# A change to a kernel

A Trainium2 kernel in raw Bass. Each change is traced through the code before it is run; then its result is given, and at the end why.

## The inputs

From the reference program:

~~~python
D_MODEL = 1024
BATCH = 1
SEQ = 256
DEPTH = 1
GRID_W = 64
CTX_LEN = 256
N_MOD = 6
NORM_EPS = 1e-6
MIX_WIDTH = D_MODEL
RET_HEADS = 4
RET_WIDTH = MIX_WIDTH // 2
RET_DV = RET_WIDTH // RET_HEADS
RET_DK = RET_DV // 2
RET_CHUNK = 128
DIFF_HEADS = 4
DIFF_WIDTH = MIX_WIDTH - RET_WIDTH
DIFF_DV = DIFF_WIDTH // DIFF_HEADS
DIFF_D = DIFF_DV // 2
Q_BLOCK = 128
ROPE_DIM = RET_DK
ROPE_BASE = 10000.0
RET_QK_COLS = RET_HEADS * RET_DK
IN_SPLITS = (RET_QK_COLS, 2 * RET_QK_COLS, 2 * RET_QK_COLS + RET_WIDTH, 2 * RET_QK_COLS + 2 * RET_WIDTH, 2 * RET_QK_COLS + 2 * RET_WIDTH + DIFF_WIDTH, 2 * RET_QK_COLS + 2 * RET_WIDTH + 2 * DIFF_WIDTH)
IN_COLS = 2 * RET_QK_COLS + 2 * RET_WIDTH + 3 * DIFF_WIDTH
PEER_HEADS = 8
PEER_NKEYS = 128
PEER_N_EXPERTS = PEER_NKEYS * PEER_NKEYS
PEER_QDIM = 256
PEER_HALF = PEER_QDIM // 2
PEER_TOPK = 16
PEER_BLOCK = 128
D_PLE = 256
D_MIX = 2 * D_MODEL
GM_WIDTH = D_MIX // 2
GM_HEADS = 8
GM_HEAD_DIM = GM_WIDTH // GM_HEADS
def setup_inputs(seed=0):
    out = dict(first_inputs(seed))
    for name, value in second_inputs(seed + 1).items():
        if name != "x":
            out[name + "_2"] = value
    return out
def setup_inputs(seed=0):
    import zlib
    import numpy as np
    out = dict(_drawn_inputs(seed))
    spreads = {}
    factors = {'norm1_g': 8.0,
     'norm2_g': 8.0,
     'ret_norm_g': 8.0,
     'diff_qk_norm_g': 8.0,
     'diff_lambda': 5.666,
     'diff_norm_g': 31.422,
     'peer_w_query': 3.233,
     'peer_sub_keys': 3.243,
     'peer_u': 3.617,
     'peer_v': 3.233,
     'gm_ln_g_2': 91.11,
     'gm_ln_b_2': 200.0,
     'conv_b_2': 29.878,
     'ple_norm_2': 200.0,
     'ple_b_gate_2': 200.0,
     'ffn1_norm_2': 8.0,
     'mix_norm_2': 4.573,
     'gm_b_s_2': 28.2,
     'gm_out_norm_2': 8.0,
     'dt_bias_2': 3.046,
     'a_log_2': 4.511,
     'd_skip_2': 52.971,
     'ssm_norm_2': 8.0,
     'ffn2_norm_2': 8.0,
     'p_2': 2.884,
     'ple_w_gate_2': 4.152,
     'ple_w_proj_2': 2.893}
    for name, (base, spread) in spreads.items():
        noise = np.random.default_rng([zlib.crc32(name.encode()), seed]).standard_normal(out[name].shape)
        drawn = base * np.exp(spread * noise) if base else spread * noise
        out[name] = __import__('jax').numpy.asarray(drawn.astype(out[name].dtype))
    for name, factor in factors.items():
        out[name] = (out[name] * factor).astype(out[name].dtype)
    return out
~~~

## The kernel

This version passes the check below. Parts that the changes do not touch are left out, as marked.

~~~python
from contextlib import ExitStack
import numpy as np
import concourse.bass as bass
from concourse import mybir
F32 = mybir.dt.float32
F32R = mybir.dt.float32r
BF16 = mybir.dt.bfloat16
U32 = mybir.dt.uint32
ALU = mybir.AluOpType
ACT = mybir.ActivationFunctionType
AXX = mybir.AxisListType.X
MUL, ADD, SUB, MAX, MIN, EQ = ALU.mult, ALU.add, ALU.subtract, ALU.max, ALU.min, ALU.is_equal
EPS = 1e-6
# ... lines 14 to 30 left out
    at, out = 0, {}
# ... lines 32 to 41 left out
    def wait_ge(self, sem, value):
        if self.passed.get(sem.name, 0) < value:
            self.passed[sem.name] = value
            self.e.wait_ge(sem, value)
# ... lines 46 to 48 left out
    def did(self, ins, sem=None):
        sem = self.own if sem is None else sem
        self.given[sem.name] = self.given.get(sem.name, 0) + 1
        self.prev = (sem, self.given[sem.name])
        return ins.then_inc(sem, 1)
def bc(ap, axis, n):
    a = ap.unsqueeze(axis)
    shape = list(a.shape)
    shape[axis] = n
    return a.broadcast_to(shape)
U_FRONT, U_OUT1, U_QUERY, U_PEER = 0, 40, 48, 64
U_FFN1, U_XBC, U_IN2, U_OUT2, U_FFN2, U_PLEP, U_PLEG, U_END = 320, 386, 398, 422, 438, 504, 506, 514
# ... lines 61 to 76 left out
    gate = base if c == 0 else base + 4 + 6 * (c - 1)
# ... lines 78 to 157 left out
GATE2 = range(40, 48)
# ... lines 159 to 164 left out
    at, u = {}, 0
# ... lines 166 to 172 left out
        before = HALF_OF["win", 0, 2] if n < NMOD + 4 else at["mod", n - 4]
# ... lines 174 to 201 left out
    bank = win_bank(p, i)
# ... lines 203 to 241 left out
SIDE += [[] for _ in range(40 - len(SIDE))]
# ... lines 243 to 252 stand in the diff
    with ExitStack() as es:
        def sb(name, *shape, dt=F32):
            return es.enter_context(nc.sbuf_tensor(name, [128, *shape], dt))
        def sem(name):
            return es.enter_context(nc.semaphore(name))
        PB = [es.enter_context(nc.psum_tensor(f"pb{i}", [128, 512], F32)) for i in range(8)]
# ... lines 259 to 261 left out
        HX = sb("HX", 2, 8, 256, dt=F32R)
# ... lines 263 to 267 left out
        crow_keep = nc.dram_tensor("crow_keep", (1024,), F32).ap()
        gate_keep = nc.dram_tensor("gate_keep", (2 * 1024,), F32).ap()
        acs_keep = nc.dram_tensor("acs_keep", (16 * 256,), F32).ap()
        modT = sb("modT", 48, 2)
        sm = sb("sm", 64)
        fsc = sb("fsc", 3, 256)
# ... lines 274 to 277 left out
        def row(name):
            return rows[:, ROFF[name][0]:ROFF[name][1]]
        ident = col("ident")
# ... lines 281 to 301 left out
        s_hi, s_lov, s_lop, s_used, s_keys = (sem("s_hi"), sem("s_lov"), sem("s_lop"), sem("s_used"),
# ... lines 303 to 310 stand in the diff
        s_sp, s_spa, s_lam, s_lama = sem("s_sp"), sem("s_spa"), sem("s_lam"), sem("s_lama")
        s_rawm = [sem(f"s_rawm{i}") for i in range(5)]
# ... lines 313 to 318 left out
        s_sc, s_mx, s_ex, s_aa, s_at, s_atc, s_av = (sem("s_sc"), sem("s_mx"), sem("s_ex"), sem("s_aa"),
# ... lines 320 to 338 stand in the diff
        s_R, s_dec, s_dexp, s_mt, s_yh, s_y = (sem("s_R"), sem("s_dec"), sem("s_dexp"), sem("s_mt"), sem("s_yh"),
# ... lines 340 to 343 left out
        s_gt, s_sg2, s_prh, s_pr, s_prt, s_pev, s_fin = (
            sem("s_gt"), sem("s_sg2"), sem("s_prh"), sem("s_pr"), sem("s_prt"), sem("s_pev"), sem("s_fin"))
# ... lines 346 to 352 left out
        def used(u):
            return ORD[u] + 1
# ... lines 355 to 392 left out
        sa, sb_, sc = sm[:, 8:24], sm[:, 24:40], sm[:, 40:56]
        lam, nlam = sm[:, 57:58], sm[:, 62:63]
        rs = sm[:, 58:62]
# ... lines 396 to 401 stand in the diff
        mod_raw = [msk[:, h, :] for h in range(4)] + [x[:, 0, :]]
        crow2 = x[:, 1, :]
        G1 = sc[:, 0:16].rearrange("p (k j) -> p k j", j=2)
        G2 = sa[:, 0:8]
# ... lines 406 to 420 left out
        gate = pjx[:, 0, 2048:3072]
        yo1 = pj(1, 0, 512)
# ... lines 423 to 426 left out
        S = a5.get(16, 128)
# ... lines 428 to 430 left out
        scr3 = qTf[:, 3072:3584]
        scaled4 = fsc[:, 0:2, :].rearrange("p a (b t) -> p (a b) t", b=2)
# ... lines 433 to 466 left out
        gT = dgn[0:8, 0, :]
# ... lines 468 to 480 left out
        f_sg = a7.get(2, 512)
        f_full = a7.get(512)
        f_mid = WR
        BK = [(4, 5), (6, 7)]
# ... lines 485 to 488 left out
        xbT = a8.get(12, 260)
# ... lines 490 to 499 left out
        acT = a8.get(2, 128)
# ... lines 501 to 506 left out
        lnst = a8.get(16)
# ... lines 508 to 515 left out
        gt = a9.get(2, 1024)
        big2 = a9.get(2048)
        pT = a9.get(2, 256)
# ... lines 519 to 525 stand in the diff
            return ap.rearrange("p (h d) -> p h d", d=128)
        def ol(k, i):
            return [HC[:, s_, (k + 4) % 8, i * 128:(i + 1) * 128] for s_ in range(2)]
        def hl(k, i):
            return [HX[:, s_, k, i * 128:(i + 1) * 128] for s_ in range(2)]
# ... lines 531 to 534 left out
        def block_of(n):
# ... lines 536 to 543 left out
            H_ = cat[k // 8]
# ... lines 545 to 558 stand in the diff
            for first, banks in ((TB_Y, (4, 5, 6, 7)), (TB_U, (6, 7)), (TB_RET, (4, 5)),
# ... lines 560 to 566 left out
        def sync_program(e):
            e.dma_start(cols[:, :], cols_d).then_inc(s_cols, 16)
            e.dma_start(crow_ctx, crow_d[1024:2048].partition_broadcast(128)).then_inc(s_crow, 16)
            e.dma_start(crow, crow_d[0:1024].partition_broadcast(128)).then_inc(s_crow, 16)
            for n in range(n_chunks):
# ... lines 572 to 575 left out
                if n == 6:
                    e.dma_start(rows[:, :], rows_d.partition_broadcast(128)).then_inc(s_rows, 16)
                if n == 10:
                    e.dma_start(dist, dist_d.rearrange("p (a b) -> p a b", a=4)).then_inc(s_dist, 16)
                if n == 11:
                    e.wait_ge(s_c2, 3)
                    e.dma_start(crow_keep.rearrange("(p d) -> p d", p=1), crow[0:1, :]).then_inc(s_ckeep, 16)
# ... lines 583 to 585 left out
                if n == U_QUERY // 2 + 4:
                    e.wait_ge(s_res, result(N_PEER, 1, 1))
                    e.dma_start(x_keep, x[:, :, :].rearrange("p i d -> p (i d)")).then_inc(s_xkeep, 16)
                if n == PEER_V[44] // 2:
                    e.wait_ge(*summed(GATE2[7]))
                    e.dma_start(x[:, :, :].rearrange("p i d -> p (i d)"), x_keep).then_inc(s_xback, 16)
                for m in MOD_ISSUE.get(n, []):
                    place, times = mod_slot(m)
                    if m < NMOD + 4:
                        e.wait_ge(*summed(7))
                        e.wait_ge(s_std, 2)
# ... lines 597 to 603 stand in the diff
                if n >= NRAW:
# ... lines 605 to 607 left out
            for i in range(2):
                for hf in range(2):
                    s_ = slice(hf * 512, (hf + 1) * 512)
                    e.wait_ge(s_fin, 2 * i + hf + 1)
                    e.dma_start(out_d[i * 128:(i + 1) * 128, s_], gt[:, i, s_]).then_inc(s_out, 16)
            e.wait_ge(s_out, 64)
        def tensor_program(e):
            t = Engine(e, s_used)
            def mm(o, l, r, start, stop):
                return e.matmul(o, l, r, start=start, stop=stop, skip_group_check=True)
# ... lines 618 to 681 left out
            for name, n, *more in FRONT:
# ... lines 683 to 764 left out
                elif name == "dblocks":
# ... lines 766 to 768 left out
                    for k in range(4):
                        if k == 3:
                            t.wait_ge(s_gcp, 1)
# ... lines 772 to 779 left out
            def last_four(us, banks, lhs, j, after=None):
                for n in range(4):
                    ins = tok_half(us[n], 0, banks, lambda i: lhs(n, i), False, n == 3)
                    if after is not None:
# ... lines 784 to 802 stand in the diff
                        beside(k)
                def rows_(k, i):
                    t.wait_ge(*done(k))
                    return lhs(k, i)
                for k in range(nk - 4):
                    for i in range(2):
                        ins = tok_half(u0 + k, i, banks, lambda i: rows_(k, i), k == 0, False)
                    t.did(ins, s_used)
                    after(k)
                if middle is not None:
                    middle()
                last_four([u0 + nk - 4 + n for n in range(4)], banks, lambda n, i: rows_(nk - 4 + n, i), j,
                          lambda n: after(nk - 4 + n))
# ... lines 816 to 822 left out
            def feat_half(u, out, j=None):
                wv = parts(u, "p (k n) -> p k n", k=8)
# ... lines 825 to 834 stand in the diff
                if c >= 2:
# ... lines 836 to 888 left out
            for c in range(64):
# ... lines 890 to 897 left out
                if c < 62:
                    for m in range(2):
                        for i in range(2):
                            ins = tok_half(PEER_V[c] + m, i, [0, 1, 2, 3], lambda i: weighed(c, m, i), c == m == 0, False)
                        t.did(ins, s_used)
# ... lines 903 to 909 stand in the diff
                    return [f_mid[:, c % 2, s_, a_:a_ + 128] for s_ in range(2)]
                def gate_up(c):
                    if c > 1:
                        t.wait_ge(s_ml, n0 + c - 1)
                    at = ffn_at(base, c)
                    for p in range(2):
# ... lines 916 to 921 stand in the diff
                        gate_up(c + 1)
                    if c < 9:
                        for m in range(2):
# ... lines 925 to 927 left out
                            t.did(ins, s_used)
# ... lines 929 to 935 stand in the diff
                for m in range(2):
# ... lines 937 to 942 stand in the diff
                            ins = mm3(PB[6][:, i * 16:(i + 1) * 16], hl(k, i), [dtp[:, s_, k, :] for s_ in range(2)],
                                      k == 0, k == 7)
                    t.did(ins, s_dt)
                if c == 3:
                    t.wait_ge(s_dta, 1)
# ... lines 948 to 950 left out
                if c == 5:
                    t.wait_ge(s_acs, 1)
# ... lines 953 to 955 left out
            def beside(name, n):
                if name == "xt":
                    t.wait_ge(s_cv, n + 1)
                    t.wait_ge(s_xb, 6)
                    if n == 3:
                        t.wait_ge(s_act, 1)
# ... lines 962 to 976 left out
                elif name == "heads":
                    t.wait_ge(s_mt, n // 4 + 1)
                    t.wait_ge(s_xdt, 2)
                    if n == 0:
                        t.wait_ge(s_cbs, 1)
# ... lines 982 to 984 left out
                    for h in range(n, n + 4):
# ... lines 986 to 990 left out
                        mm(yb1, mt[:, r, 2, j, :], xdt[:, 0, hs], True, False)
                        ins = mm(yb1, mt[:, r, 1, j, :], xdt[:, 1, hs], False, True)
# ... lines 993 to 999 stand in the diff
                            t.wait_ge(s_um, hb + 1)
# ... lines 1001 to 1004 left out
                elif name == "ubt":
                    t.wait_ge(s_un, 2)
                    t.wait_ge(s_xs, 8)
# ... lines 1008 to 1012 left out
            for gi in range(6):
                b0 = 2 * (gi % 2)
                for hh in range(4):
# ... lines 1016 to 1018 left out
                    if gi >= 2:
                        t.wait_ge(s_uvz, 2 * gi - 2)
# ... lines 1021 to 1027 left out
            t.wait_ge(s_uvz, 12)
# ... lines 1029 to 1034 left out
            for i in (1, 0):
                for k in range(2):
                    ins = tok_half(U_PLEP + k, i, [4, 5, 6, 7],
# ... lines 1038 to 1046 stand in the diff
            def act(out, in_, func, scale=1.0, bias=None, acc=None, sig=None, free=False):
                if not free:
                    a.settle()
                kw = {} if bias is None else {"bias": bias}
                if acc is not None:
                    kw["accum_out"] = acc
                a.did(e.activation(out, in_, func, scale=scale, **kw), sig)
            def ahead(u, only=False):
                nonlocal made
                while made < (ORD[u] + 1 if only else REACH[u]):
                    w = SPLIT[made]
                    a.wait_ge(*landed(w))
                    if made >= NH:
                        a.wait_ge(s_used, made - NH + 1)
                    act(w_hi[:, made % NH, :], raw_half(w), ACT.Copy, sig=s_hi)
                    made += 1
# ... lines 1063 to 1081 left out
            def halves_squared(j, i, scr_):
                for hf in range(2):
                    a.wait_ge(s_res, result(j, i, hf))
# ... lines 1085 to 1134 stand in the diff
                    act(scr, src[:, i, :], ACT.Square, scale=1.0 / 32, acc=rs[:, 2 * j + i:2 * j + i + 1])
                act(rs[:, 2 * j:2 * j + 2], rs[:, 2 * j:2 * j + 2], ACT.Sqrt, bias=epsc, sig=s_std)
            def qk_rows(n):
                return pj(n, 1536, 2048) if n < 2 else pj(n - 2, 2048, 2560)
            for name, n, *more in FRONT:
# ... lines 1140 to 1192 left out
                elif name == "weigh" and n % 4 == 3:
# ... lines 1194 to 1199 left out
                    for h in range(4):
                        act(sq_junk[i][:, h * 128:(h + 1) * 128], yv[:, i, 512 + h * 128:640 + h * 128], ACT.Square,
                            acc=r16[:, 8 + 4 * i + h:9 + 4 * i + h], sig=s_dsq if h == 3 else None, free=h > 0)
# ... lines 1203 to 1214 left out
                elif name == "rweigh" and n == 3:
                    a.wait_ge(s_ry, 4)
                    for h in range(4):
                        act(sq_junk[1][:, h * 128:(h + 1) * 128], PB[6][:, h * 128:(h + 1) * 128], ACT.Square,
                            acc=r16[:, h:h + 1], sig=s_rsq if h == 3 else None, free=h > 0)
                elif name == "dblocks":
                    a.wait_ge(s_gtn, 1)
# ... lines 1222 to 1228 left out
                    act(r16[:, 0:8], r16[:, 0:8], ACT.Sqrt, sig=s_rs)
# ... lines 1230 to 1236 stand in the diff
                    act(Ss[i][:, 2 * c:2 * c + 2, :].rearrange("p a b -> p (a b)"),
                        PB[6 + c % 2][:, 256 * i:256 * i + 256], ACT.Copy, sig=s_kse)
            for c in range(8):
                for m in range(2):
                    ahead(U_QUERY + 2 * c + m)
                a.wait_ge(s_used, used(U_QUERY + 2 * c + 1))
# ... lines 1243 to 1247 left out
            def gelu(c):
                a.wait_ge(s_used, used(PEER_U[c] + 1))
# ... lines 1250 to 1280 left out
            for c in range(64):
# ... lines 1282 to 1294 left out
                if c == 48:
                    a.wait_ge(s_gtn, 2)
                    act(gT, PB[6][0:8, 0:128], ACT.Copy, sig=s_gcp)
            norm(N_F1, PEER_V[63] + 1, f_scr)
            def ffn(base, n0):
                def gate_up(c):
# ... lines 1301 to 1312 stand in the diff
                    act(f_mid[:, c % 2, 0, :], f_full, ACT.Copy, sig=s_mh)
# ... lines 1314 to 1328 left out
            def activated(m):
                a.wait_ge(s_conv, m + 1)
# ... lines 1331 to 1391 left out
            for gi, (dst, f) in enumerate([(m_v, ACT.Gelu), (m_v, ACT.Gelu), (m_u, ACT.Gelu), (m_u, ACT.Gelu),
                                           (m_z, ACT.Silu), (m_z, ACT.Silu)]):
                for hh in range(4):
# ... lines 1395 to 1405 stand in the diff
                ahead(U_OUT2 + k)
# ... lines 1407 to 1413 left out
            for i in range(2):
                for hf in range(2):
                    o = gt[:, i, hf * 512:(hf + 1) * 512]
                    a.wait_ge(s_gt, 2 * i + hf + 1)
# ... lines 1418 to 1423 left out
        def vector_program(e):
            v = Engine(e, s_v)
            made = 0
            def tt(out, a_, b_, op, sig=None, free=False):
                if not free:
                    v.settle()
                v.did(e.tensor_tensor(out, a_, b_, op), sig)
            def ts(out, a_, c0, c1=None, op0=MUL, op1=None, sig=None):
                v.settle()
                if op1 is None:
                    v.did(e.tensor_scalar(out, a_, c0, None, op0), sig)
                else:
                    v.did(e.tensor_scalar(out, a_, c0, c1, op0, op1), sig)
            def stt(out, a_, s_, b_, op0=MUL, op1=ADD, sig=None, free=False):
                if not free:
                    v.settle()
                v.did(e.scalar_tensor_tensor(out, a_, s_, b_, op0, op1), sig)
            def cp(out, a_, sig=None):
                v.settle()
                v.did(e.tensor_copy(out, a_), sig)
# ... lines 1444 to 1449 left out
            def ahead(u):
                nonlocal made
                while made < REACH[u]:
                    w = SPLIT[made]
                    if w not in LO_POOL:
                        v.wait_ge(s_hi, made + 1)
                        tt(w_lo[:, made % NH, :], raw_half(w), w_hi[:, made % NH, :].bitcast(F32), SUB, sig=s_lov)
                    made += 1
# ... lines 1458 to 1494 left out
            def inverse(j, i):
# ... lines 1496 to 1548 stand in the diff
                    v.wait_ge(*landed(u))
# ... lines 1550 to 1556 left out
            def gains(h):
# ... lines 1558 to 1564 left out
                s_ = slice(2 * h, 2 * h + 2)
# ... lines 1566 to 1711 left out
            def gated(i, gate_, yo):
                v.wait_ge(s_grow, 16 if gate_ is gate else 32)
                for hf in range(2):
                    xx = x[:, i, hf * 512:(hf + 1) * 512]
                    tt(yo, PB[2 * i + hf][:, :], gate_[:, hf * 512:(hf + 1) * 512], MUL)
# ... lines 1717 to 1723 stand in the diff
                    v.settle()
# ... lines 1725 to 1855 left out
            norm(N_F1, PEER_V[63] + 1, lambda i: gated(i, gate5, actb[:, 0, :]))
# ... lines 1857 to 1865 stand in the diff
                    v.wait_ge(s_mh, n0 + c + 1)
                    tt(f_mid[:, c % 2, 1, :], f_full, f_mid[:, c % 2, 0, :].bitcast(F32), SUB, sig=s_ml)
                gate_up(0)
                for c in range(11):
# ... lines 1870 to 1875 left out
                    if n0 and c == 5:
                        v.wait_ge(s_prh, 1)
                        tt(pr[:, 1].rearrange("p k t -> p (k t)"), pT.rearrange("p a b -> p (a b)"),
                           pr[:, 0].rearrange("p k t -> p (k t)").bitcast(F32), SUB, sig=s_pr)
# ... lines 1880 to 1886 stand in the diff
            tt(dtp[:, 1], dtw, dtp[:, 0].bitcast(F32), SUB, sig=s_dw)
# ... lines 1888 to 1894 stand in the diff
            for c in range(6):
# ... lines 1896 to 1909 stand in the diff
                    ts(an, an, -1.0)
                    tt(dta, dt, bc(an, 1, 2), MUL, sig=s_dta)
            def beside(name, n):
                if name == "conv":
                    convolved(n)
                elif name == "cbs":
                    v.wait_ge(s_cb, 1)
                    for k in range(2):
                        s_ = slice(k * 128, (k + 1) * 128)
# ... lines 1919 to 1921 left out
                elif name in ("xdt", "xd"):
                    xv = xs[:, n, :].rearrange("p (h d) -> p h d", d=64)
                    if name == "xdt":
                        v.wait_ge(s_xs, 8)
# ... lines 1926 to 1994 left out
                elif name == "yscale":
                    v.wait_ge(s_ys, 1)
                    rcp(lnst[:, 6:10], lnst[:, 6:10])
                    for i in range(2):
                        for g_ in range(2):
                            s_ = slice(g_ * 512, (g_ + 1) * 512)
# ... lines 2001 to 2010 left out
            def added(i):
                for hf in range(2):
                    xx = x[:, i, hf * 512:(hf + 1) * 512]
# ... lines 2014 to 2019 left out
            v.wait_ge(s_big, 32)
# ... lines 2021 to 2027 stand in the diff
                    v.wait_ge(s_sg2, 2 * i + hf + 1)
                    tt(gt[:, i, s_], gt[:, i, s_], prs[:, s_] if i else PB[4 + hf][:, :], MUL, free=True)
                    tt(x[:, i, s_], x[:, i, s_], gt[:, i, s_], ADD, sig=s_res)
            def scaled_rows(i):
                v.wait_ge(s_std, 2 + 2 * N_END + i + 1)
                rcp(root_[:, i:i + 1], root_[:, i:i + 1])
                for hf in range(2):
                    s_ = slice(hf * 512, (hf + 1) * 512)
                    stt(gt[:, i, s_], x[:, i, s_], root_[:, i:i + 1], big2[:, 1024 + hf * 512:1536 + hf * 512], MUL, MUL,
                        sig=s_fin)
            v.wait_ge(s_t0, N_END + 1)
            gates(0)
            gated_rows(0)
            v.wait_ge(s_used, used(U_PLEG + 7))
# ... lines 2042 to 2045 left out
        def gpsimd_program(e):
            p = Engine(e, s_p)
            made = 0
            def ahead(u):
                nonlocal made
                while made < REACH[u]:
                    w = SPLIT[made]
                    if w in LO_POOL:
                        if w in (U_PEER + 7, U_PEER + 20):
                            p.wait_ge(*LOW[w - 1])
                        p.wait_ge(s_hi, made + 1)
                        p.settle()
# ... lines 2058 to 2087 stand in the diff
            e.dma_start(big2, bigrows_d[2048:4096].partition_broadcast(128)).then_inc(s_big, 16)
            e.dma_start(pT, pT_d.rearrange("p (k t) -> p k t", k=2)).then_inc(s_pt, 16)
# ... lines 2090 to 2183 left out
~~~

## The check

Each version is built for the chip and then run in the instruction-level simulator with its race detector on. The run must end, and the outputs must be finite and agree with the reference within bounds. A version can fail by a data race, a semaphore race, a deadlock, NaN or inf, wrong values, a read of memory that it has not written, or a refusal by the build. The simulator fills memory that was never written with NaN and refuses most reads of bytes that still belong to an earlier tile.

## Change 1, to the kernel above

~~~diff
--- before.py
+++ after.py
@@ -243,10 +243,12 @@
 N_PEER, N_F1, N_MIX, N_F2, N_PLE, N_END = range(6)
 def result(j, i, half):
     return 4 * j + 2 * i + half + 1
-def turned_at(j, i, k):
-    return 16 * j + 8 * i + k + 1
-def bank_turned(j, i, k):
-    return turned_at(j, i, k if i else 7 if j == N_PEER else k // 4 * 4 + 3)
+def turned_at(i, k):
+    return 8 * i + k + 1
+def bank_turned(i, k):
+    return turned_at(i, k if i else 7)
+def both_turned(j, k):
+    return 16 + 8 * (j - 1) + k + 1
 CTX_AT = {0: -256, 1: 256 - 512, 4: 768 - 2048, 5: 1280 - 2560}
 def program(nc, wall, keys_d, cols_d, rows_d, bigrows_d, crow_d, wmod_d, dist_d, x_d, ctx_d, pT_d, gws_d, out_d, n_chunks):
     assert n_chunks * 2 == U_END
@@ -303,8 +305,8 @@
                                               sem("s_keys"))
         s_std = sem("s_std")
         s_tr, s_f, s_fh, s_fl = sem("s_tr"), sem("s_f"), sem("s_fh"), sem("s_fl")
-        s_nd, s_nt, s_nf, s_nh, s_nl, s_eps = (sem("s_nd"), sem("s_nt"), sem("s_nf"), sem("s_nh"), sem("s_nl"),
-                                               sem("s_eps"))
+        s_nd, s_nt, s_nf, s_nh, s_nl = sem("s_nd"), sem("s_nt"), sem("s_nf"), sem("s_nh"), sem("s_nl")
+        s_set = sem("s_set")
         s_t0 = sem("s_t0")
         s_xkeep, s_xback = sem("s_xkeep"), sem("s_xback")
         s_res = sem("s_res")
@@ -320,19 +322,20 @@
                                                      sem("s_at"), sem("s_atc"), sem("s_av"))
         s_rr, s_rv, s_rs, s_ret, s_ycp, s_dn = sem("s_rr"), sem("s_rv"), sem("s_rs"), sem("s_ret"), sem("s_ycp"), sem("s_dn")
         s_dsq = sem("s_dsq")
-        s_gadd, s_gtn, s_gcp, s_gkeep, s_grow, s_ckeep, s_cback = (
-            sem("s_gadd"), sem("s_gtn"), sem("s_gcp"), sem("s_gkeep"), sem("s_grow"), sem("s_ckeep"), sem("s_cback"))
+        s_inv, s_gr = sem("s_inv"), sem("s_gr")
+        s_gadd, s_gtn, s_gcp, s_keep, s_grow, s_ckeep = (sem("s_gadd"), sem("s_gtn"), sem("s_gcp"), sem("s_keep"),
+                                                         sem("s_grow"), sem("s_ckeep"))
         s_qa, s_ks, s_kse = sem("s_qa"), sem("s_ks"), sem("s_kse")
         s_gs, s_ge, s_sel, s_selt, s_selc = (sem("s_gs"), sem("s_ge"), sem("s_sel"), sem("s_selt"),
                                                    sem("s_selc"))
         s_ob, s_oa, s_g, s_gc = sem("s_ob"), sem("s_oa"), sem("s_g"), sem("s_gc")
         s_gelu, s_w, s_wh, s_wl = sem("s_gelu"), sem("s_w"), sem("s_wh"), sem("s_wl")
         s_sg, s_mf, s_mh, s_ml = sem("s_sg"), sem("s_mf"), sem("s_mh"), sem("s_ml")
-        s_zero, s_gwm, s_dwh, s_dw, s_xb, s_dt, s_an, s_dta = (
-            sem("s_zero"), sem("s_gwm"), sem("s_dwh"), sem("s_dw"), sem("s_xb"), sem("s_dt"), sem("s_an"),
+        s_dwh, s_dw, s_xb, s_dt, s_an, s_dta = (
+            sem("s_dwh"), sem("s_dw"), sem("s_xb"), sem("s_dt"), sem("s_an"),
             sem("s_dta"))
-        s_cs, s_acs, s_act, s_ackeep, s_conv0, s_conv, s_cv, s_xt, s_xs, s_cb, s_cbs, s_xdt = (
-            sem("s_cs"), sem("s_acs"), sem("s_act"), sem("s_ackeep"), sem("s_conv0"), sem("s_conv"), sem("s_cv"), sem("s_xt"), sem("s_xs"),
+        s_cs, s_acs, s_act, s_conv0, s_conv, s_cv, s_xt, s_xs, s_cb, s_cbs, s_xdt = (
+            sem("s_cs"), sem("s_acs"), sem("s_act"), sem("s_conv0"), sem("s_conv"), sem("s_cv"), sem("s_xt"), sem("s_xs"),
             sem("s_cb"), sem("s_cbs"), sem("s_xdt"))
         s_uvz, s_vc, s_vsq, s_vv, s_vs, s_v2 = (sem("s_uvz"), sem("s_vc"), sem("s_vsq"), sem("s_vv"),
                                                 sem("s_vs"), sem("s_v2"))
@@ -396,6 +399,7 @@
         epsc = sm[:, 56:57]
         part, root_ = sb_[:, 0:2], sb_[:, 2:4]
         dgn = fsc[:, 2, :].rearrange("p (i t) -> p i t", i=2)
+        inv, ones, half_inv = fsc[:, 0, :], fsc[:, 1, 0:128], sb_[:, 8:10]
         c2 = col("c2")
         c2v = c2.rearrange("p (k j) -> p k j", j=2)
         pm = [PB[6 + b][:, 0:16].rearrange("p (n j) -> p n j", j=2) for b in range(2)]
@@ -519,7 +523,7 @@
         prs = a9.get(1024)
         p_scr = a9.get(512)
         pr = HCf[:, 2048:3072].rearrange("p (s k t) -> p s k t", s=2, k=2)
-        GT_BANK = [0, 1, 6, 7]
+        GT_BANK = [6, 7, 0, 1]
         def heads8(ap):
             return ap.rearrange("p (h d) -> p h d", d=64)
         def heads4(ap):
@@ -545,14 +549,12 @@
             return H_[:, 0, k % 8, :], H_[:, 1, k % 8, :], col("catg")[:, k:k + 1], None
         def norm_gain(j, k):
             return G2[:, k:k + 1] if j == N_PEER else col({N_F1: "f1", N_MIX: "mixn", N_F2: "f2", N_PLE: "plen"}[j])[:, k:k + 1]
-        def turn_banks(j):
-            return [2, 3] if j == N_PLE else [2, 3, 0, 1]
-        def norm_bank(j, i, k):
-            if i == 0 and j == N_PEER:
+        def norm_bank(i, k):
+            if i == 0:
                 return PB[k % 2][:, (k // 2) * 128:(k // 2 + 1) * 128]
-            if i == 0:
-                return PB[k // 4][:, (k % 4) * 128:(k % 4 + 1) * 128]
-            return PB[turn_banks(j)[k % len(turn_banks(j))]][:, 0:128]
+            return PB[[2, 3, 0, 1][k % 4]][:, 0:128]
+        def rows_bank(k):
+            return PB[k // 2][:, (k % 2) * 256:(k % 2) * 256 + 256]
         def norm_half(s_, i, k):
             return HX[:, s_, k, i * 128:(i + 1) * 128]
         def bank_of(n):
@@ -597,7 +599,7 @@
                     elif m == GATE2[0]:
                         e.wait_ge(s_w, 24)
                         e.wait_ge(s_ckeep, 16)
-                        e.dma_start(crow2, crow_keep.partition_broadcast(128)).then_inc(s_cback, 16)
+                        e.dma_start(crow2, crow_keep.partition_broadcast(128)).then_inc(s_rawm[4], 16)
                     else:
                         e.wait_ge(*summed(m - (1 if m in GATE2 else 4)))
                     e.dma_start(mod_raw[place], wmod_d[m - NMOD]).then_inc(s_rawm[place], 16)
@@ -784,19 +786,40 @@
                         after(n)
                 t.did(ins, s_t0)
                 for n in range(4):
-                    if n == 3 and j != N_END:
-                        turn_rows(j, 0)
+                    if n == 3 and j == N_PEER:
+                        turn_normed(0)
+                    if n == 2 and j in (N_F1, N_MIX, N_F2, N_PLE):
+                        t.wait_ge(s_res, result(j, 0, 1))
+                        turn_rows(0, range(4))
                     t.did(tok_half(us[n], 1, banks, lambda i: lhs(n, i), False, n == 3), s_used)
-            def turn_rows(j, i):
-                t.wait_ge(s_res, result(j, i, 1))
-                t.wait_ge(s_nd, 4 + 2 * j + i + 1)
-                n = len(turn_banks(j))
+            def turn_normed(i):
+                t.wait_ge(s_res, result(N_PEER, i, 1))
+                t.wait_ge(s_nd, 4 + i + 1)
                 for k in range(8):
-                    if i and k >= n:
-                        t.wait_ge(s_nl, turned_at(j, 1, k - n))
+                    if i and k >= 4:
+                        t.wait_ge(s_nl, turned_at(1, k - 4))
                     elif i and k >= 2:
-                        t.wait_ge(s_nl, turned_at(j, 0, 7))
-                    t.did(mm(norm_bank(j, i, k), x[:, i, k * 128:(k + 1) * 128], dgn[:, i, :], True, True), s_nt)
+                        t.wait_ge(s_nl, turned_at(0, 7))
+                    t.did(mm(norm_bank(i, k), x[:, i, k * 128:(k + 1) * 128], dgn[:, i, :], True, True), s_nt)
+            def turn_rows(i, ks):
+                for k in ks:
+                    ins = e.transpose(rows_bank(k)[:, i * 128:(i + 1) * 128], x[:, i, k * 128:(k + 1) * 128], ident)
+                    if i:
+                        t.did(ins, s_nt)
+            def turn_rest(j):
+                t.wait_ge(s_res, result(j, 1, 0))
+                turn_rows(1, range(4))
+                t.wait_ge(s_res, result(j, 1, 1))
+                for k in range(4, 8):
+                    turn_rows(0, [k])
+                    turn_rows(1, [k])
+            def inverse_rows(j):
+                t.wait_ge(s_set, 2)
+                t.wait_ge(s_nd, 4 + 2 * j + 2)
+                t.wait_ge(s_nl, both_turned(j, 1))
+                for i in range(2):
+                    ins = mm(PB[0][:, i * 128:(i + 1) * 128], ones, dgn[:, i, :], True, True)
+                t.did(ins, s_inv)
             def tok_major(u0, nk, banks, lhs, done, j, beside=None, middle=None):
                 def after(k):
                     if beside is not None:
@@ -825,10 +848,10 @@
                 t.wait_ge(*LOW[u])
                 for k in range(8):
                     if j is not None:
-                        t.wait_ge(s_nl, turned_at(j, 1, k))
+                        t.wait_ge(s_nl, both_turned(j, k) if j else turned_at(1, k))
                     ins = mm3(out, [v_[:, k, :] for v_ in wv], [HX[:, s_, k, :] for s_ in range(2)], k == 0, k == 7)
                 t.did(ins, s_used)
-            turn_rows(N_PEER, 1)
+            turn_normed(1)
             def key_scores(c):
                 t.wait_ge(s_keys, 16)
                 t.wait_ge(s_qa, c + 1)
@@ -903,7 +926,7 @@
             last_four([PEER_V[62], PEER_V[62] + 1, PEER_V[63], PEER_V[63] + 1], [0, 1, 2, 3],
                       lambda n, i: weighed(62 + n // 2, n % 2, i), N_F1)
             def ffn(base, j, n0):
-                turn_rows(j, 1)
+                turn_rest(j)
                 def mids(c, m, i):
                     t.wait_ge(s_ml, n0 + c + 1)
                     a_ = m * 256 + i * 128
@@ -916,6 +939,8 @@
                         for m in range(2):
                             feat_half(at[p] + m, PB[BK[c % 2][p]][:, m * 256:(m + 1) * 256],
                                       j if c == p == m == 0 else None)
+                        if c == p == 0:
+                            inverse_rows(j)
                 gate_up(0)
                 for c in range(11):
                     if c < 10:
@@ -929,7 +954,7 @@
                 last_four([base + 62 + n for n in range(4)], [0, 1, 2, 3],
                           lambda n, i: mids(9 + n // 2, n % 2, i), j + 1)
             ffn(U_FFN1, N_F1, 0)
-            turn_rows(N_MIX, 1)
+            turn_rest(N_MIX)
             for c in range(6):
                 if c >= 2:
                     t.wait_ge(s_xb, c - 1)
@@ -937,6 +962,7 @@
                     feat_half(U_XBC + 2 * c + m, PB[4 + c % 2][:, m * 256:(m + 1) * 256],
                               N_MIX if c == m == 0 else None)
                 if c == 0:
+                    inverse_rows(N_MIX)
                     t.wait_ge(s_dw, 1)
                     for i in range(2):
                         for k in range(8):
@@ -993,7 +1019,7 @@
                     t.did(ins, s_yh)
                 elif name == "gm":
                     t.wait_ge(s_v2, 2)
-                    t.wait_ge(s_gwm, 1)
+                    t.wait_ge(s_set, 4)
                     t.wait_ge(s_y, 2)
                     for hb in range(2):
                         if n:
@@ -1038,9 +1064,13 @@
                                    lambda i: [pr[:, s_, k, i * 128:(i + 1) * 128] for s_ in range(2)], k == 0, k == 1)
                     if i == 0 or k == 1:
                         t.did(ins, s_prt if i else s_used)
-            turn_rows(N_PLE, 1)
+            turn_rest(N_PLE)
             t.wait_ge(s_pev, 2)
-            tok_major(U_PLEG, 8, GT_BANK, hl, lambda k: (s_nl, turned_at(N_PLE, 1, k)), N_END)
+            def ple_rows(k, i):
+                if i:
+                    t.wait_ge(s_nl, both_turned(N_PLE, max(k, 3)))
+                return hl(k, i)
+            tok_major(U_PLEG, 8, GT_BANK, ple_rows, lambda k: (s_nl, both_turned(N_PLE, k)), N_END)
         def scalar_program(e):
             a = Engine(e, s_a)
             made = 0
@@ -1085,50 +1115,50 @@
                     act(scr_, x[:, i, hf * 512:(hf + 1) * 512], ACT.Square, scale=1.0 / 32,
                         acc=rs[:, 2 * i + hf:2 * i + hf + 1])
                     if hf == 0:
-                        a.wait_ge(s_eps, 1)
+                        a.wait_ge(s_set, 1)
                         act(part[:, i:i + 1], rs[:, 2 * i:2 * i + 1], ACT.Identity, bias=epsc)
             def squares(j, i, scr_):
                 halves_squared(j, i, scr_)
                 act(root_[:, i:i + 1], rs[:, 2 * i + 1:2 * i + 2], ACT.Sqrt, bias=part[:, i:i + 1], sig=s_std)
-            def highs(j, i, ks=range(8)):
+            def normed_highs(i, ks):
                 for k in ks:
-                    if j == N_PEER:
-                        if k % 2:
-                            a.wait_ge(s_nt, bank_turned(j, i, k))
-                            if 8 * i + k >= 4:
-                                a.wait_ge(s_nl, 8 * i + k - 3)
-                            act(scaled4[:, k % 4, :], norm_bank(j, i, k), ACT.Identity, scale=G2[:, k:k + 1],
-                                bias=modT[:, 24 + k, 0:1])
-                        else:
-                            a.wait_ge(s_nf, 4 * i + k // 2 + 1)
-                        act(norm_half(0, i, k), scaled4[:, k % 4, :], ACT.Copy, sig=s_nh)
+                    if k % 2:
+                        a.wait_ge(s_nt, bank_turned(i, k))
+                        if 8 * i + k >= 4:
+                            a.wait_ge(s_nl, 8 * i + k - 3)
+                        act(scaled4[:, k % 4, :], norm_bank(i, k), ACT.Identity, scale=G2[:, k:k + 1],
+                            bias=modT[:, 24 + k, 0:1])
                     else:
-                        a.wait_ge(s_nt, bank_turned(j, i, k))
-                        act(norm_half(0, i, k), norm_bank(j, i, k), ACT.Copy, scale=norm_gain(j, k), sig=s_nh,
-                            free=True)
-            def norm(j, last, scr_):
-                squares(j, 0, scr_)
+                        a.wait_ge(s_nf, 4 * i + k // 2 + 1)
+                    act(norm_half(0, i, k), scaled4[:, k % 4, :], ACT.Copy, sig=s_nh)
+            def normed(last, scr_):
+                squares(N_PEER, 0, scr_)
                 ahead(last - 2)
                 ahead(last - 1)
-                if j == N_PEER:
-                    highs(j, 0, range(2))
-                    squares(j, 1, scr_)
-                    highs(j, 0, range(2, 8))
-                else:
-                    highs(j, 0)
-                    squares(j, 1, scr_)
+                normed_highs(0, range(2))
+                squares(N_PEER, 1, scr_)
+                normed_highs(0, range(2, 8))
+                ahead(last)
+                normed_highs(1, range(8))
+            def norm(j, last, scr_):
+                ahead(last - 2)
+                ahead(last - 1)
+                squares(j, 0, scr_)
                 ahead(last)
                 if j == N_PLE:
                     a.wait_ge(s_prt, 1)
                     for hf in range(2):
                         act(prs[:, hf * 512:(hf + 1) * 512], PB[6 + hf][:, :], ACT.Copy, sig=s_pev)
-                highs(j, 1)
+                for k in range(8):
+                    a.wait_ge(s_nt, both_turned(j, k // 2 * 2 + 1))
+                    act(HX[:, 0, k, :], rows_bank(k), ACT.Copy, scale=norm_gain(j, k), sig=s_nh, free=True)
+                squares(j, 1, scr_)
             a.wait_ge(s_cols, 16)
             act(c2, c2, ACT.Silu, sig=s_c2)
             a.wait_ge(s_crow, 32)
             for r in (crow_ctx, crow):
                 act(r, r, ACT.Silu, sig=s_c2)
-            a.wait_ge(s_eps, 1)
+            a.wait_ge(s_set, 1)
             for j, (src, here) in enumerate(((x, s_x), (ctx, s_ctx))):
                 a.wait_ge(here, 16)
                 for i in range(2):
@@ -1230,7 +1260,7 @@
             for k in range(4):
                 high(TB_RET + k)
             ahead(U_OUT1 + 4)
-            norm(N_PEER, U_OUT1 + 7, scr3)
+            normed(U_OUT1 + 7, scr3)
             def scores_out(c):
                 a.wait_ge(s_ks, c + 1)
                 for i in range(2):
@@ -1301,12 +1331,10 @@
                     at = ffn_at(base, c)
                     for m in range(2):
                         ahead(at[0] + m)
-                    a.wait_ge(s_used, used(at[0] + 1))
-                    if c > 1:
-                        a.wait_ge(s_ml, n0 + c - 1)
-                    act(f_sg[:, c % 2, :], PB[BK[c % 2][0]][:, :], ACT.Silu, sig=s_sg)
                     for m in range(2):
                         ahead(at[1] + m)
+                    a.wait_ge(s_gr, n0 + c + 1)
+                    act(f_sg[:, c % 2, :], f_sg[:, c % 2, :], ACT.Silu, sig=s_sg)
                     a.wait_ge(s_mf, n0 + c + 1)
                     if c > 1:
                         a.wait_ge(s_used, used(ffn_at(base, c - 2)[2] + 1))
@@ -1395,11 +1423,12 @@
                     ahead(U_IN2 + 4 * gi + hh)
                     if hh == 3:
                         a.wait_ge(s_used, used(U_IN2 + 4 * gi + 3))
+                        a.wait_ge(s_nd, 4 + 2 * N_MIX + 2)
                         if gi == 4:
                             a.wait_ge(s_dec, 2)
                         for i in range(2):
                             act(dst[:, i, (gi % 2) * 512:(gi % 2 + 1) * 512], PB[2 * (gi % 2) + i][:, :], f,
-                                acc=lnst[:, 10 + 2 * i + gi:11 + 2 * i + gi] if gi < 2 else None, sig=s_uvz)
+                                scale=root_[:, i:i + 1], acc=lnst[:, 10 + 2 * i + gi:11 + 2 * i + gi] if gi < 2 else None, sig=s_uvz)
                     for step in SIDE[4 * gi + hh]:
                         beside(*step)
             for k in range(13):
@@ -1496,53 +1525,56 @@
                 v.wait_ge(s_std, 2 + 2 * j + i + 1)
                 rcp(root_[:, i:i + 1], root_[:, i:i + 1])
                 ts(dgn[:, i, :], ident, root_[:, i:i + 1], sig=s_nd)
-            def norm_lows(j, i, ks):
+            def normed_lows(i, ks):
                 def difference(k):
-                    v.wait_ge(s_nh, turned_at(j, i, k))
+                    v.wait_ge(s_nh, turned_at(i, k))
                     tt(norm_half(1, i, k), scaled4[:, k % 4, :], norm_half(0, i, k).bitcast(F32), SUB, sig=s_nl, free=True)
                 for k in ks:
-                    if j == N_PEER:
-                        if k % 2 == 0:
-                            v.wait_ge(s_nt, bank_turned(j, i, k))
-                            ts(scaled4[:, k % 4, :], norm_bank(j, i, k), G2[:, k:k + 1], modT[:, 24 + k, 0:1], MUL, ADD,
-                               sig=s_nf)
-                        if k > ks[0]:
-                            difference(k - 1)
-                    else:
-                        v.wait_ge(s_nh, bank_turned(j, i, k))
-                        stt(norm_half(1, i, k), norm_bank(j, i, k), norm_gain(j, k), norm_half(0, i, k).bitcast(F32), MUL,
-                            SUB, sig=s_nl, free=True)
-                if j == N_PEER:
-                    difference(ks[-1])
+                    if k % 2 == 0:
+                        v.wait_ge(s_nt, bank_turned(i, k))
+                        ts(scaled4[:, k % 4, :], norm_bank(i, k), G2[:, k:k + 1], modT[:, 24 + k, 0:1], MUL, ADD, sig=s_nf)
+                    if k > ks[0]:
+                        difference(k - 1)
+                difference(ks[-1])
+            def normed(last, add):
+                v.wait_ge(s_t0, N_PEER + 1)
+                add(0)
+                inverse(N_PEER, 0)
+                ahead(last - 2)
+                ahead(last - 1)
+                normed_lows(0, range(2))
+                v.wait_ge(s_used, used(last))
+                add(1)
+                normed_lows(0, range(2, 4))
+                inverse(N_PEER, 1)
+                normed_lows(0, range(4, 8))
+                normed_lows(1, range(8))
             def norm(j, last, add):
                 v.wait_ge(s_t0, j + 1)
                 add(0)
-                inverse(j, 0)
                 ahead(last - 2)
                 ahead(last - 1)
-                if j == N_PEER:
-                    norm_lows(j, 0, range(2))
-                    v.wait_ge(s_used, used(last))
-                    add(1)
-                    norm_lows(j, 0, range(2, 4))
-                    inverse(j, 1)
-                    norm_lows(j, 0, range(4, 8))
-                else:
-                    norm_lows(j, 0, range(4))
-                    v.wait_ge(s_used, used(last))
-                    add(1)
-                    norm_lows(j, 0, range(4, 8))
-                    inverse(j, 1)
-                norm_lows(j, 1, range(8))
+                v.wait_ge(s_used, used(last))
+                add(1)
+                for k in range(8):
+                    v.wait_ge(s_nh, both_turned(j, k))
+                    stt(HX[:, 1, k, :], rows_bank(k), norm_gain(j, k), HX[:, 0, k, :].bitcast(F32), MUL, SUB, sig=s_nl,
+                        free=True)
+                ahead(last)
+                for i in range(2):
+                    inverse(j, i)
+                ts(half_inv, root_, 0.5)
+            def inverse_rows(n):
+                v.wait_ge(s_inv, n + 1)
+                cp(inv, PB[0][:, 0:256])
             def mod_block(n):
                 c_ = crow
                 if n >= NMOD:
                     place, times = mod_slot(n)
                     w = mod_raw[place]
+                    if n >= GATE2[0]:
+                        times, c_ = times + 1, crow2
                     v.wait_ge(s_rawm[place], 16 * times + 16)
-                    if n >= GATE2[0]:
-                        v.wait_ge(s_cback, 16)
-                        c_ = crow2
                 else:
                     u = HALF_OF["mod", n]
                     w = raw_half(u)
@@ -1717,7 +1749,7 @@
                     tt(xx, xx, yo, ADD, sig=s_res)
             turn(TB_RET, 4)
             ahead(U_OUT1 + 4)
-            norm(N_PEER, U_OUT1 + 7, lambda i: gated(i, gate, yo1))
+            normed(U_OUT1 + 7, lambda i: gated(i, gate, yo1))
             def top16(jobs):
                 for half_ in range(2):
                     c_ = slice(8 * half_, 8 * half_ + 8)
@@ -1857,9 +1889,15 @@
             def ffn(base, n0):
                 def gate_up(c):
                     at = ffn_at(base, c)
-                    for p in range(2):
-                        for m in range(2):
-                            ahead(at[p] + m)
+                    for m in range(2):
+                        ahead(at[0] + m)
+                    if c == 0:
+                        inverse_rows(2 if n0 else 0)
+                    v.wait_ge(s_used, used(at[0] + 1))
+                    tt(f_sg[:, c % 2, :].rearrange("p (m t) -> p m t", m=2),
+                       PB[BK[c % 2][0]][:, :].rearrange("p (m t) -> p m t", m=2), bc(inv, 1, 2), MUL, sig=s_gr)
+                    for m in range(2):
+                        ahead(at[1] + m)
                     v.wait_ge(s_sg, n0 + c + 1)
                     v.wait_ge(s_used, used(at[1] + 1))
                     tt(f_full, f_sg[:, c % 2, :], PB[BK[c % 2][1]][:, :], MUL, sig=s_mf)
@@ -1880,7 +1918,7 @@
             def halved(i):
                 for hf in range(2):
                     xx = x[:, i, hf * 512:(hf + 1) * 512]
-                    stt(xx, PB[2 * i + hf][:, :], 0.5, xx, MUL, ADD, sig=s_res, free=True)
+                    stt(xx, PB[2 * i + hf][:, :], half_inv[:, i:i + 1], xx, MUL, ADD, sig=s_res, free=True)
             ffn(U_FFN1, 0)
             norm(N_MIX, U_FFN1 + 65, halved)
             v.wait_ge(s_dwh, 1)
@@ -1888,7 +1926,7 @@
             cw = col("convw").rearrange("p (m k) -> p m k", k=4)
             def convolved(m):
                 v.wait_ge(s_conv0, m + 1)
-                v.wait_ge(s_zero, 1)
+                v.wait_ge(s_set, 3)
                 for k in range(3):
                     stt(cvT[:, m, :], xbT[:, m, 1 + k:257 + k], cw[:, m, k:k + 1], cvT[:, m, :],
                         sig=s_conv if k == 2 else None)
@@ -1896,14 +1934,17 @@
                 for m in range(2):
                     ahead(U_XBC + 2 * c + m)
                 v.wait_ge(s_used, used(U_XBC + 2 * c + 1))
-                cp(xbT[:, 2 * c:2 * c + 2, 4:260], PB[4 + c % 2][:, :].rearrange("p (a b) -> p a b", a=2), sig=s_xb)
+                if c == 0:
+                    inverse_rows(1)
+                tt(xbT[:, 2 * c:2 * c + 2, 4:260], PB[4 + c % 2][:, :].rearrange("p (a b) -> p a b", a=2), bc(inv, 1, 2), MUL,
+                   sig=s_xb)
                 if c:
                     convolved(2 * c - 2)
                     convolved(2 * c - 1)
                 if c == 1:
                     v.wait_ge(s_dt, 1)
                     for i in range(2):
-                        tt(dt[:, i, :], PB[6][:, i * 16:(i + 1) * 16], row("dtb"), ADD)
+                        stt(dt[:, i, :], PB[6][:, i * 16:(i + 1) * 16], root_[:, i:i + 1], row("dtb"), MUL, ADD)
                     softplus(1, tmp[:, 0, :], dtf, tmp[:, 1, :], tmp[:, 2, :], dtaf, 1)
                     cp(dtf, tmp[:, 0, :])
                     v.wait_ge(s_an, 1)
@@ -2021,7 +2062,8 @@
             def gates(i):
                 for hf in range(2):
                     s_ = slice(hf * 512, (hf + 1) * 512)
-                    tt(gt[:, i, s_], PB[GT_BANK[2 * i + hf]][:, :], big2[:, s_], ADD, sig=s_gt, free=True)
+                    stt(gt[:, i, s_], PB[GT_BANK[2 * i + hf]][:, :], root_[:, i:i + 1], big2[:, s_], MUL, ADD, sig=s_gt,
+                        free=True)
             def gated_rows(i):
                 for hf in range(2):
                     s_ = slice(hf * 512, (hf + 1) * 512)
@@ -2058,30 +2100,31 @@
                         p.did(e.tensor_tensor(w_lo[:, made % NH, :], raw_half(w),
                                               w_hi[:, made % NH, :].bitcast(F32), SUB), s_lop)
                     made += 1
-            p.did(e.memset(epsc, EPS), s_eps)
+            p.did(e.memset(epsc, EPS), s_set)
             ahead(HALF_OF["win", 5, 3])
             def gate_row(n, place):
                 keep = gate_keep[n * 1024:(n + 1) * 1024]
                 p.wait_ge(s_gcp, n + 1)
-                e.dma_start(keep.rearrange("(k t) -> k t", k=8), gT).then_inc(s_gkeep, 16)
-                p.wait_ge(s_gkeep, 16 * n + 16)
+                e.dma_start(keep.rearrange("(k t) -> k t", k=8), gT).then_inc(s_keep, 16)
+                p.wait_ge(s_keep, 16 * n + 16)
                 e.dma_start(place, keep.partition_broadcast(128)).then_inc(s_grow, 16)
             p.wait_ge(s_av, 8)
             gate_row(0, gate)
             ahead(PEER_U[15] + 1)
             p.wait_ge(s_w, 24)
+            p.did(e.memset(ones, 1.0), s_set)
             gate_row(1, gate5)
             p.wait_ge(s_res, result(N_MIX, 1, 1))
             e.dma_start(big[:, 0:2048], bigrows_d[0:2048].partition_broadcast(128)).then_inc(s_big, 16)
             e.dma_start(gw, gws_d.rearrange("p (h t) -> p h t", h=8)).then_inc(s_gw, 16)
-            p.did(e.memset(xbT[:, :, 0:4], 0.0), s_zero)
+            p.did(e.memset(xbT[:, :, 0:4], 0.0), s_set)
             p.wait_ge(s_gw, 16)
             p.settle()
             p.did(e.affine_select(out=gw, in_=gw, pattern=[[0, 8], [1, 128]], compare_op=ALU.is_ge, fill=0.0, base=0,
-                                  channel_multiplier=-1), s_gwm)
+                                  channel_multiplier=-1), s_set)
             p.wait_ge(s_act, 1)
-            e.dma_start(acs_keep.rearrange("(h t) -> h t", h=16), acT[0:16, :, :].rearrange("p a b -> p (a b)")).then_inc(s_ackeep, 16)
-            p.wait_ge(s_ackeep, 16)
+            e.dma_start(acs_keep.rearrange("(h t) -> h t", h=16), acT[0:16, :, :].rearrange("p a b -> p (a b)")).then_inc(s_keep, 16)
+            p.wait_ge(s_keep, 48)
             for b in range(2):
                 e.dma_start(R[b], acs_keep[b * 2048:(b + 1) * 2048].partition_broadcast(128)).then_inc(s_R, 16)
             p.wait_ge(s_res, result(N_F2, 1, 1))
~~~

### Trace

1. The hunks in order.
- Count helpers: `turned_at(i, k)` and `bank_turned(i, k)` now serve N_PEER only; `both_turned(j, k)` = 16 + 8(j-1) + k + 1.
- `s_eps`, `s_zero`, `s_gwm` become `s_set`; `s_gkeep`, `s_ackeep` become `s_keep`; `s_cback` becomes `s_rawm[4]`; `s_inv`, `s_gr` are new.
- `inv`, `ones` lie in `fsc` rows 0 and 1; `half_inv` is `sb_[:, 8:10]`.
- `GT_BANK` becomes [6, 7, 0, 1]. `rows_bank(k)` is PB[k//2], 256 columns at (k%2)*256.
- TensorE: `turn_normed`, `turn_rows`, `turn_rest`, `inverse_rows`, `ple_rows`.
- ScalarE: `normed`, a new `norm`, an in-place Silu, `scale=root_` on the uvz reads.
- VectorE: `normed`, a new `norm`, `inverse_rows`, gate scaling, `half_inv` in `halved`, scaling of xbT, dt and gates.
- Pool: the `ones` memset and the merged counts.

2. `s_set`: the Pool program gives 1 (`epsc`), 2 (`ones`), 3 (`xbT`), 4 (`affine_select`). The readers wait 1, 2, 3 and 4 for those. All come from one engine, and waits on other work separate 1, 2 and 3; `p.settle()` stands before 4. The values match.

3. `s_keep`: `gate_row(0)` waits 16, `gate_row(1)` waits 32, the acs store waits 48. Each DMA is waited for before the next is issued, so no partial count from a later DMA can fill an earlier one.

4. `s_rawm[4]`: can the `crow2` load and the first GATE2 load confuse each other? Both may be in flight. VectorE adds one to `times`; with `times` = 0 it waits 32, the full total of the two. `mod_slot` is left out, but the printed issue guard `summed(m - 1)` keeps later GATE2 loads serial: 48 next, and so on. The Trainium skill's page on DMA warns about sharing one semaphore at partial totals; here the wait takes the whole total, so it closes.

5. Counts for norms: N_PEER gives `s_nt`, `s_nh`, `s_nl` 16 each. N_F1 has j=1: k=0 gives 17, k=7 gives 24. `turn_rows` increments only for i=1, eight times per norm. N_PLE has j=4: 41 to 48. `s_nd`: 4 from the front, 6 after N_PEER, 8 after N_F1; `4 + 2*j + 2` with j=1 is 8. `s_inv`: F1, MIX, F2 wait 1, 2, 3. All agree.

6. Arithmetic: HX now holds gain times unnormalised x. `ones` transposed times `dgn` gives the inverse of token t in every partition, and `bc(inv, 1, 2)` matches `(m t)` with t=256. The gate is scaled before Silu; the up factor is unscaled, so the product owes one inverse per token, which `half_inv` supplies at the output. dt, xbT, u, v, z and the ple gates each receive their factor. Values are consistent.

7. Scalar operands on VectorE: `halved` and `gates` use `free=True`. Are their operands settled? The `rcp` of `root_` is followed by `ts(dgn...)`, which settles; `ts(half_inv...)` is followed by the settled copy in `inverse_rows`. The reads come later. `root_` is rewritten by ScalarE only after the next `s_res`, and `half_inv` is a separate copy, so `halved(1)` survives the rewrite. Other users of `sb_[:, 8:10]` stand in omitted lines.

8. Turning: at n=2 TensorE waits `s_res` result(j,0,1), then transposes k 0..3 of i=0 into PB[0], PB[1], already read by `add(0)`. `tok_half(..., 1, ...)` writes PB[2], PB[3]. `turn_rest` waits result(j,1,0) for the first half of x[:,1], then result(j,1,1) before PB[2], PB[3]. VectorE's `add(0)` precedes its `ahead`, and nothing there waits on this norm's ScalarE work, so no cycle appears.

9. `inverse_rows(j)` writes PB[0] after `s_nl` reaches both_turned(j,1), when k=0 and k=1 are consumed. VectorE copies it out before its first `s_ml` or `s_xb`; TensorE waits one of these before writing PB[0] again. `ones` sits over `scaled4`, whose last readers finished before `s_w` 24.

10. FFN: VectorE writes `f_sg[:, c % 2, :]` at c; ScalarE waits `s_gr` n0+c+1 and applies Silu in place; VectorE waits `s_sg` n0+c+1. At c=2 slot 0 was last read by VectorE's own product at c=0, settled. At c=10 the same holds with c=8. The removed ScalarE wait on `s_ml` is replaced by this chain.

11. PLE: i=0 accumulates in PB[6], PB[7] after `s_pev` 2. i=1 uses PB[0], PB[1]; `max(k, 3)` makes k=0 wait `s_nl` 44, when rows 0..3 are consumed. Closed.

12. The remaining place is the reading of `rows_bank`. ScalarE runs `a.wait_ge(s_nt, both_turned(j, k // 2 * 2 + 1))` and then `act(HX[:, 0, k, :], rows_bank(k), ..., sig=s_nh, free=True)`. For N_F1, k=0 and k=1 both need `s_nt` 18, and both read PB[0]: columns 0:256 and 256:512. VectorE runs `v.wait_ge(s_nh, both_turned(j, k))`, for k=0 the value 17, then `stt` reading PB[0] columns 0:256. After `s_nh` reaches 17, does anything hold ScalarE's k=1 read off PB[0]? Its `s_nt` wait is already met, it has `free=True`, and it has no wait on `s_nl`. So ScalarE's read of PB[0] and VectorE's read of PB[0] are unordered, on all 128 partitions.

13. Is a pair of reads harmless? The Trainium skill's page on PSUM states that any two different engines on one bank and quadrant collide, reads against reads included, at disjoint columns too. The middle pair repeats it: k=4 signals `s_nh` 21, VectorE reads PB[2] while ScalarE reads k=5 in PB[2]. The last trip, k=7, has no later ScalarE row in PB[3]. The four norms N_F1, N_MIX, N_F2 and N_PLE share this loop.

14. What the removed code did: `v.wait_ge(s_nh, bank_turned(j, i, k))` with `k // 4 * 4 + 3` made VectorE wait until ScalarE had left the whole bank for i=0; for i=1 successive k used different banks. In N_PEER, i=0, even k in PB[0] go to VectorE and odd k in PB[1] to ScalarE. The new loop keeps the bank-wide wait for `s_nt` and drops it for `s_nh`.

15. Weighing: counts, arithmetic, buffer reuse and waits for the merged semaphores hold on the printed lines. The unordered PB[k//2] reads between ScalarE and VectorE are the one fault found, first met at N_F1 with k=0 against k=1, and the schedule invites it since ScalarE issues k=1 immediately. The doubt left is whether the detector counts a pair of reads. The forecast is a PSUM bank conflict.

Verdict before the run: it fails with a data race (chance of passing: 30 in 100).

### Result

The version failed with a data race.

~~~text
PsumBankConflict: PSUM bank conflict (core 0): DVE READ(pb0) and the earlier Activation READ(pb0) both use PSUM bank 0, partitions 0-31, and nothing orders them: the earlier instruction is Activation instruction #711 and engine DVE is only synchronized with Activation instructions through #710.
Prior Instruction I-16863 : ACT Activation out=[dt.float32r@HX_set+256:[[4096, 128], [1, 256]]] in=[dt.float32@pb0_set+256:[[512, 128], [1, 256]], 0, dt.float32@cols_set+89:[[972, 128], [1, 1]], 0] func=ActivationFunctionType.Copy  update:S[s_nh]++1
Current Instruction I-20919 : DVE TensorScalarPtr wait:S[s_nh]>=17 out=[dt.float32r@HX_set+2048:[[4096, 128], [1, 256]]] in=[dt.float32@pb0_set:[[512, 128], [1, 256]], dt.float32@cols_set+88:[[972, 128], [1, 1]], dt.float32@HX_set:[[4096, 128], [1, 256]]] op0=AluOpType.mult reverse0=False op1=AluOpType.subtract reverse1=False apply_transpose=False is_tensor_scalar_addr=False is_scalar_tensor_tensor=True is_tensor_tensor_scan=False negate_second_output=False  update:S[s_nl]++1
~~~

## Trying a fix

Step 12: Activation #711 is its `k=1` read (`pb0_set+256`, `HX_set+256`). The DVE `stt` for `k=0` waits `s_nh` 17, which covers only #710. The wait needs the bank-final count, 18 here, as `s_nt` already has.

~~~diff
--- before.py
+++ after.py
@@ -1558,5 +1558,5 @@
                 add(1)
                 for k in range(8):
-                    v.wait_ge(s_nh, both_turned(j, k))
+                    v.wait_ge(s_nh, both_turned(j, k // 2 * 2 + 1))
                     stt(HX[:, 1, k, :], rows_bank(k), norm_gain(j, k), HX[:, 0, k, :].bitcast(F32), MUL, SUB, sig=s_nl,
                         free=True)
~~~

VectorE now enters each `rows_bank` only after ScalarE has left it, with `s_nh` at 18, 20, 22 and 24 for N_F1. ScalarE's loop waits only for `s_nt`, so no cycle arises, and `inverse_rows` still follows both readers through `s_nl`. All four norms are mended. The remaining risk is a second fault hidden in left-out lines, such as another user of `sb_[:, 8:10]`, or in the later scaling. Chance of passing: 82 in 100.

The patched version passed the check.

The run confirms that waiting for the bank's last `s_nh` count orders these reads at all four norms, and that nothing behind them fails the check; the patched version was not run on a chip. The patch cures the fault and keeps the packed banks. It gives up only VectorE's even-`k` start beside ScalarE's odd-`k` read of the same bank, which was the conflict itself.

## Why change 1 failed

The rule that decides the case is in the message and in the Trainium skill's page on PSUM: two engines may not use one bank and quadrant at once, reads included. Before the change, VectorE's `bank_turned` wait covered the whole bank for i=0, and for i=1 successive k lay in different banks.

On a chip the fault would show where the reads overlap in time: that page reports `PSUM_COLLISION` and mostly wrong data for such a read pair.

The trace in hindsight. The forecast was right, and steps 12 and 13 decided it; step 14 names the protection that the change removed. The result settles the doubt in step 15: the detector does count a pair of reads. The later pairs, such as k=4 against k=5 in PB[2], follow from the same code, though no run showed them alone. Step 4 rested on the left-out `mod_slot`, and steps 7 and 9 on left-out uses of `sb_[:, 8:10]` and `scaled4`. The patched version keeps the code of all three, and the check raised nothing there.

To carry over. When a change packs more rows into one PSUM bank, or replaces a bank-wide wait by a per-row one, check every pair of engines that use the same 32-partition quadrant of that bank, reads against reads and disjoint columns included.
